# A change to a kernel

A Trainium2 kernel in raw Bass. Each change is traced through the code before it is run; then its result is given, and at the end why.

## The inputs

From the reference program:

~~~python
D_MODEL = 4096
BATCH = 1
SEQ = 256
DEPTH = 1
HEAD_DIM = 128
Q_BLOCK = 128
SUPER_LEN = 1024
ROPE_THETA = 10000.0
NORM_EPS = 1e-6
SB_HEADS = 4
DSA_HEADS = 4
DSA_KV_HEADS = 1
DSA_IDX_HEADS = 4
DSA_IDX_DIM = 64
DSA_TOPK = 256
NSA_HEADS = 4
NSA_KV_HEADS = 1
NSA_CMP_LEN = 32
NSA_CMP_STRIDE = 16
NSA_SLC_LEN = 32
NSA_N_SEL = 8
NSA_WINDOW = 512
NSA_FORCED_SCORE = 1e4
DIL_PATTERNS = ((128, 1), (512, 4), (2048, 16))
DIL_GROUPS = len(DIL_PATTERNS)
DIL_HEADS_PER_GROUP = 2
DIL_MAX_WINDOW = max(w for w, _ in DIL_PATTERNS)
N_BRANCHES = 4
GATE_RANK = 256
PEER_HEADS = 8
PEER_N_KEYS = 64
PEER_EXPERTS = PEER_N_KEYS ** 2
PEER_KEY_DIM = 128
PEER_TOPK = 16
SB_W = SB_HEADS * HEAD_DIM
DSA_Q_W = DSA_HEADS * HEAD_DIM
DSA_KV_W = DSA_KV_HEADS * HEAD_DIM
DSA_IQ_W = DSA_IDX_HEADS * DSA_IDX_DIM
NSA_Q_W = NSA_HEADS * HEAD_DIM
NSA_KV_W = NSA_KV_HEADS * HEAD_DIM
DIL_Q_W = DIL_GROUPS * DIL_HEADS_PER_GROUP * HEAD_DIM
DIL_KV_W = DIL_HEADS_PER_GROUP * HEAD_DIM
def setup_inputs(seed: int = 0) -> dict:
    key = jax.random.key(seed)
    ks = jax.random.split(key, 16)
    def nrm(k, shape, scale):
        return jax.random.normal(k, shape, jnp.float32) * scale
    return {
        'x': nrm(ks[0], (BATCH, SEQ, D_MODEL), 1.0),
        'norm_mix': 1.0 + nrm(ks[1], (DEPTH, D_MODEL), 0.02),
        'w_in': nrm(ks[2], (DEPTH, D_MODEL, IN_WIDTH), D_MODEL ** -0.5),
        'qk_gain': 1.0 + nrm(ks[3], (DEPTH, N_QK_GAINS, HEAD_DIM), 0.02),
        'nsa_pe': nrm(ks[4], (DEPTH, 2, NSA_CMP_LEN, HEAD_DIM), 0.1),
        'nsa_w1': nrm(ks[5], (DEPTH, 2, NSA_CMP_LEN, HEAD_DIM, HEAD_DIM), (NSA_CMP_LEN * HEAD_DIM) ** -0.5),
        'nsa_w2': nrm(ks[6], (DEPTH, 2, HEAD_DIM, HEAD_DIM), HEAD_DIM ** -0.5),
        'gate_down': nrm(ks[7], (DEPTH, D_MODEL, GATE_RANK), D_MODEL ** -0.5),
        'gate_up': nrm(ks[8], (DEPTH, N_BRANCHES, GATE_RANK, D_MODEL), GATE_RANK ** -0.5),
        'w_branch': nrm(ks[9], (DEPTH, BRANCH_WIDTH, D_MODEL), SB_W ** -0.5),
        'w_out': nrm(ks[10], (DEPTH, D_MODEL, D_MODEL), D_MODEL ** -0.5),
        'norm_ffn': 1.0 + nrm(ks[11], (DEPTH, D_MODEL), 0.02),
        'peer_wq': nrm(ks[12], (DEPTH, D_MODEL, PEER_HEADS * PEER_KEY_DIM), D_MODEL ** -0.5),
        'peer_subkeys': nrm(ks[13], (DEPTH, PEER_HEADS, 2, PEER_N_KEYS, PEER_KEY_DIM // 2), (PEER_KEY_DIM // 2) ** -0.5),
        'peer_u': nrm(ks[14], (DEPTH, PEER_EXPERTS, D_MODEL), D_MODEL ** -0.5),
        'peer_v': nrm(ks[15], (DEPTH, PEER_EXPERTS, D_MODEL), (PEER_HEADS * PEER_TOPK) ** -0.5),
    }
def setup_inputs(seed=0):
    import zlib
    import numpy as np
    out = dict(_drawn_inputs(seed))
    spreads = {}
    factors = {'norm_mix': 3.2, 'qk_gain': 8.0, 'nsa_pe': 3.708, 'norm_ffn': 23.199}
    for name, (base, spread) in spreads.items():
        noise = np.random.default_rng([zlib.crc32(name.encode()), seed]).standard_normal(out[name].shape)
        drawn = base * np.exp(spread * noise) if base else spread * noise
        out[name] = __import__('jax').numpy.asarray(drawn.astype(out[name].dtype))
    for name, factor in factors.items():
        out[name] = (out[name] * factor).astype(out[name].dtype)
    return out
~~~

## The kernel

This version passes the check below. Parts that the changes do not touch are left out, as marked.

~~~python
import numpy as np
import concourse.bass as bass
from concourse import mybir
F32 = mybir.dt.float32
F32R = mybir.dt.float32r
BF16 = mybir.dt.bfloat16
U32 = mybir.dt.uint32
ALU = mybir.AluOpType
ACT = mybir.ActivationFunctionType
AX = mybir.AxisListType.X
P = 128
S = 256
NT = S // P
D = 4096
KT = D // P
# ... lines 16 to 26 left out
NCOL = 5456
# ... lines 28 to 42 left out
RING = 4
LEAD = RING - 1
CPG = KT // 2
GRP = D // 512
MERGE = ("b", "c", "d", "a")
MIX_K = {"b": 4, "c": 4, "d": 2, "a": 4}
CH_MIX = NG1 * CPG
# ... lines 50 to 53 left out
CH_OUT = _c
CH_WQ = CH_OUT + GRP * CPG
CH_U = CH_WQ + 2 * CPG
CH_V = CH_U + GRP * CPG
CH_END = CH_V + GRP * CPG
# ... lines 59 to 65 left out
KB = 1024
# ... lines 67 to 72 left out
TURNS = [(52, 0, "i", (0, 1)), (53, 1, "i", (2, 3)), (54, 2, "i", (4,)),
         (61, 2, "b", (5, 6)), (62, 3, "b", (0, 1)), (64, 2, "b", (2, 3)), (65, 3, "b", (4,)),
         (104, 3, "c", (0, 1)), (106, 2, "c", (2, 3)), (107, 3, "c", (4, 5)),
         (144, 2, "d", (0, 1)), (146, 2, "d", (2, 3)), (148, 2, "d", (4, 5)), (150, 2, "d", (6, 7)),
         (182, 0, "a", (0, 1)), (183, 1, "a", (2, 3)), (184, 2, "a", (4, 5)), (185, 3, "a", (6, 7))]
Z_TURN = 152
# ... lines 79 to 85 stand in the diff
CMP_OUT = 95
PASSES = [("b", 0, 0), ("b", 1, 0),
          ("c", 0, 1), ("c", 0, 2), ("c", 0, 0), ("c", 1, 1), ("c", 1, 2), ("c", 1, 0),
          ("d", 0, 0), ("d", 1, 0)]
PASS_AT = (75, 82, 110, 117, 124, 131, 138, 145, 157, 165)
STICK_Z, STICK_SUM, STICK_V = (189, 205), (201, 218), (213, 225)
STICK_ABS, STICK_EXP, STICK_LN, STICK_EXPS, STICK_HI = (192, 208), (195, 210), (198, 213), (210, 222), (216, 228)
# ... lines 93 to 99 stand in the diff
UNITS = 4
STEPS = 5 * UNITS + 1
TURN_Q, COPY_Q, SCORE_K, COPY_K = 2, 6, 6, 10
# ... lines 103 to 105 left out
SCATTER_AT = PICKS_TURN + LEAD + 2
ROUND_AT = {SCATTER_AT + n + n // 11: n for n in range(ROUNDS)}
PUT_END = max(ROUND_AT) + LEAD + 1
WEIGH_AT = {max(PUT_END + 2 + q, CH_V + CPG // 2 + 3 + q - 14 if q >= 14 else 0): q for q in range(CPG)}
# ... lines 110 to 123 left out
def build(nc, io):
# ... lines 125 to 129 left out
    def at(name, shape, dt, off):
        return nc.alloc_sbuf_tensor_at(name, shape, dt, offset=off)
# ... lines 132 to 137 left out
    xt_hi = at("xt_hi", [P, KT, S], F32R, XT0)
    xt_lo = at("xt_lo", [P, KT, S], F32R, XT0 + 32 * KB)
# ... lines 140 to 142 left out
    xt_raw = at("xt_raw", [P, KT, S], F32, MG0)
    rows = at("rows", [P, NT, D], F32, MG0)
# ... lines 145 to 153 left out
    ident = const("ident", [P, P])
    g_mix = const("g_mix", [P, KT])
    g_ffn = const("g_ffn", [P, KT])
    small = const("small", [P, 320])
    PJ0 = cursor[0]
    proj = const("proj", [P, NT, NCOL])
    row = NCOL * 4
    def over(name, shape, col):
        first = PJ0 + col * 4 // 512 * 512
        second = PJ0 + (row + col * 4 + (0 if col else 511)) // 512 * 512
        return at(name + "_hi", shape, F32R, first), at(name + "_lo", shape, F32R, second)
    warm = at("warm", [P, 5 * P], BF16, PJ0)
# ... lines 166 to 171 stand in the diff
    dil = const("dil", [P, NT, 3, S])
    gate = at("gate", [P, 2, NT, 512], F32, tail0)
    rope = const("rope", [P, 3, NT, 64])
# ... lines 175 to 242 left out
    h_rows = at("h_rows", [P, NT, D], F32, PJ0)
    used = [0]
    def piece(n, parts=P):
# ... lines 246 to 255 left out
    side = nc.alloc_psum_tensor("side", [P, 4, 512], F32)
    def sems(*names):
        return [nc.alloc_semaphore(n) for n in names]
    raw_loaded = sems(*(f"raw_loaded{i}" for i in range(RING)))
    hi_ready, lo_ready, chunk_used = sems("hi_ready", "lo_ready", "chunk_used")
    warm_ready, zero_ready = sems("warm_ready", "zero_ready")
    bank_free = sems("bank_free0", "bank_free1")
    xt_loaded = sems(*(f"xt_loaded{i}" for i in range(CPG)))
    rows_loaded = sems(*(f"rows_loaded{i}" for i in range(2 * NT)))
    g_mix_loaded, ident_loaded, attn_loaded, x_loaded, dil_loaded = sems(
        "g_mix_loaded", "ident_loaded", "attn_loaded", "x_loaded", "dil_loaded")
    cmp_loaded = {n: nc.alloc_semaphore("cmp_loaded_" + n) for n in "abcd"}
# ... lines 268 to 274 stand in the diff
    z_turned, z_hi_done, z_lo_done = sems("z_turned", "z_hi_done", "z_lo_done")
    index_ready, index_read, nsa_gate_ready = sems("index_ready", "index_read", "nsa_gate_ready")
    scores_ready, row_max_ready, exp_ready = sems("scores_ready", "row_max_ready", "exp_ready")
    probs_ready, probs_turned, probs_copied = sems("probs_ready", "probs_turned", "probs_copied")
    pv_done, out_hi_done, out_lo_done = sems("pv_done", "out_hi_done", "out_lo_done")
    cmp_blocks, cmp_hidden, cmp_act, cmp_out = sems("cmp_blocks", "cmp_hidden", "cmp_act", "cmp_out")
    cmp_square, cmp_rstd, cmp_normed, cmp_turned, cmp_ready = sems(
        "cmp_square", "cmp_rstd", "cmp_normed", "cmp_turned", "cmp_ready")
    stick_scores, stick_soft, stick_masked = sems("stick_scores", "stick_soft", "stick_masked")
    stick_sums, stick_arg, stick_exp, stick_weights = sems("stick_sums", "stick_arg", "stick_exp", "stick_weights")
    stick_out, stick_hi, stick_lo = sems("stick_out", "stick_hi", "stick_lo")
    gate_used, pq_turned, pq_copied = sems("gate_used", "pq_turned", "pq_copied")
    key_scores, picks_shifted, picks_exp = sems("key_scores", "picks_shifted", "picks_exp")
# ... lines 288 to 293 stand in the diff
    gates_hi = nc.alloc_semaphore("gates_hi")
    h_stored, h_loaded, gates_put = sems("h_stored", "h_loaded", "gates_put")
    hot_c_ready, hot_q_ready, scattered = sems("hot_c_ready", "hot_q_ready", "scattered")
    wmat_ready, wmat_hi, wmat_lo = sems("wmat_ready", "wmat_hi", "wmat_lo")
    dve_chain, act_chain, pool_chain = sems("dve_chain", "act_chain", "pool_chain")
# ... lines 299 to 309 left out
    def flat(ap):
        return ap.rearrange("p a b -> p (a b)")
# ... lines 312 to 325 left out
    def mix_place(slot):
        for b in MERGE:
            per = 1 + MIX_K[b] // 2
            if MIX_CH[b] <= slot < MIX_CH[b] + GRP * per:
                return b, (slot - MIX_CH[b]) // per, (slot - MIX_CH[b]) % per
    def mix_end(b, n):
        return MIX_CH[b] + (n + 1) * (1 + MIX_K[b] // 2) - 1
# ... lines 333 to 342 stand in the diff
    MOVE_OUT = (BLOCK + 2, BLOCK + 3)
    MOVE_IN = BLOCK + 5
    with nc.Block() as block:
        @block.sync
        def _(sp):
            def load(src, slot, width, used_by=None):
                if used_by is not None:
                    sp.wait_ge(lo_ready, used_by)
                sp.dma_start(w_raw[:, slot, 0:width], src).then_inc(raw_loaded[slot], 16)
            def load_xt(c):
                sp.dma_start(xt_raw[:, 2 * c:2 * c + 2, :], io["xt"][:, 2 * c:2 * c + 2, :]).then_inc(xt_loaded[c], 16)
# ... lines 354 to 357 left out
            def in_tile(chunk, cols):
                return io["w_in"][bass.ds(chunk, 1)].rearrange("a p (j n) -> (a p) j n", j=2)[:, :, cols]
            def load_in(chunk, g, slot, used_by=None):
                if used_by is not None:
                    sp.wait_ge(lo_ready, used_by)
                into = w_raw[:, slot, 0:2 * in_width(g)].rearrange("p (j n) -> p j n", j=2)
                end = FIRST + SKEW * g
                if g:
                    sp.dma_start(into[:, :, 0:512 - end], in_tile(chunk - CPG, slice(end - SKEW, W1C)))\
# ... lines 367 to 372 stand in the diff
                    load_xt(c + 1)
            for c in range(CPG, 3 * CPG):
                load_in(c, c // CPG, c % RING, c - RING + 1)
                if 0 <= c - CPG - CONST_AT < len(constants):
                    name, t, loaded = constants[c - CPG - CONST_AT]
                    sp.dma_start(t[:], io[name]).then_inc(loaded, 16)
            for g in range(3, NG1):
                with sp.Fori(g * CPG // RING, (g + 1) * CPG // RING) as m:
                    for c in range(RING):
                        load_in(m * RING + c, g, c, m * RING + (c - RING + 1))
# ... lines 383 to 392 stand in the diff
                             h_rows[:, h, (GRP - 1) * 512:GRP * 512]).then_inc(last_stored, 16)
            sp.wait_ge(last_stored, 16 * NT)
        @block.tensor
        def _(pe):
            def products(parity, chunk, slot, lhs, k0, width, first, last):
# ... lines 398 to 407 left out
                mm.then_inc(chunk_used, 1)
            def first_products(chunk, slot, width):
# ... lines 410 to 413 left out
                for j in range(2):
                    pe.wait_ge(xt_hi_done, k0 + j + 1)
                    for h in range(NT):
                        pe.matmul(o[h], xt(k0 + j, h)[0], wh[j], start=k0 + j == 0, stop=False)
                for j in range(2):
                    pe.wait_ge(xt_lo_done, k0 + j + 1)
# ... lines 420 to 425 left out
                mm.then_inc(chunk_used, 1)
# ... lines 427 to 430 left out
            def branch_products(chunk, slot, lhs, k0, first, last, before):
# ... lines 432 to 446 left out
                mm.then_inc(chunk_used, 1)
            def xt(k, h):
# ... lines 449 to 458 left out
            def turn(n):
                s, b, br, blocks = TURNS[n]
                if br == "i":
                    pe.wait_ge(ident_loaded, 32)
# ... lines 463 to 467 left out
                else:
                    pe.wait_ge(heads_ready, "bcd".index(br) * NT + NT)
# ... lines 470 to 486 left out
            def turn_z():
                last = max(n for n, t in enumerate(TURNS) if t[0] < Z_TURN)
                pe.wait_ge(turned_copied, last + 1)
# ... lines 490 to 527 left out
            def cmp_turn():
                pe.wait_ge(cmp_normed, 1)
                pe.transpose(side[:, 2, 64:64 + NCMP], k_cmp[:], ident[0:NCMP, 0:NCMP]).then_inc(cmp_turned, 1)
# ... lines 531 to 596 left out
            def stick_cumulate(u):
                pe.wait_ge(stick_loaded, 48)
                pe.wait_ge(stick_masked, u + 1)
                if u:
                    pe.wait_ge(stick_lo, 1)
# ... lines 602 to 608 left out
            def stick_values(u):
                pe.wait_ge(stick_weights, u + 1)
                for r in range(2):
                    for s in range(2):
                        col = A_V + (2 * u + r) * HD
# ... lines 614 to 631 stand in the diff
                for r in range(2):
                    for h in range(NT):
                        mm = pe.transpose(side[:, n, r * S + h * P:r * S + (h + 1) * P],
                                          peer_q[:, h, (2 * n + r) * HD:(2 * n + r + 1) * HD], ident[:])
# ... lines 636 to 664 left out
            def between(s):
# ... lines 666 to 685 left out
                if s in STICK_Z:
                    stick_z_scores(STICK_Z.index(s))
                if s in STICK_SUM:
# ... lines 689 to 696 stand in the diff
                for n in range(2):
                    if s == CH_WQ + CPG * (n + 1) + SCORE_K:
                        score_keys(n)
# ... lines 700 to 704 left out
            for s in range(CH_MIX):
# ... lines 706 to 713 left out
            for s in range(CH_MIX, CH_OUT):
# ... lines 715 to 721 left out
                else:
                    if n == 0 and j == 1:
                        pe.wait_ge(out_lo_done, {"b": 2, "c": 4, "d": 6, "a": 6}[b])
                        if b == "a":
                            pe.wait_ge(stick_lo, 2)
                    branch_products(s, s % RING, by_tile(ot[b]), 2 * (j - 1), j == 1, j == MIX_K[b] // 2, before)
                between(s)
            for s in range(CH_OUT, CH_V):
# ... lines 730 to 733 left out
                if g in (0, GRP):
                    base_q = 0 if g == 0 else KT // 2
                    pe.wait_ge(xt_lo_done, KT + base_q + c + 1)
# ... lines 737 to 751 left out
            def last_products(parity, slot, k0):
                pe.wait_ge(lo_ready, CH_END)
                for h in range(NT):
# ... lines 755 to 761 left out
                    mm.then_inc(last_half if h == 0 else chunk_used, 1)
            outputs(0, 1)
            with pe.Fori(1, GRP // 2 - 1) as m:
                for k in range(2):
                    outputs(m, k)
            outputs(GRP // 2 - 1, 0)
            outputs(GRP // 2 - 1, 1, CPG - 1)
            last_products((GN_V + 1) % 2, (CPG - 1) % RING, KT - 2)
        @block.scalar
# ... lines 771 to 777 stand in the diff
                if not (isinstance(chunk, int) and chunk < RING):
                    act.wait_ge(chunk_used, chunk - (RING - 1))
                nc.scalar.activation(w_hi[:, slot, 0:width], w_raw[:, slot, 0:width], ACT.Copy).then_inc(hi_ready, 1)
# ... lines 781 to 787 stand in the diff
                    if i > 1:
                        act.wait_ge(squares_done, 4 + i - 1)
                    out = square[:, half]
                nc.scalar.activation(out, rows[:, h, half], ACT.Square, accum_out=ms[:, i:i + 1])\
                    .then_inc(squares_done, 1)
            def evacuate_in(g):
                act.wait_ge(chunk_used, g * CPG + CPG)
# ... lines 795 to 803 left out
            def copy_turned(n):
# ... lines 805 to 808 left out
                parts, w = 64 if br == "i" else P, len(blocks) * S
                nc.scalar.activation(flat(feat[br][0:parts, blocks[0]:blocks[-1] + 1, :]), side[0:parts, b, 0:w],
                                     ACT.Copy).then_inc(turned_copied, 1)
# ... lines 812 to 815 left out
            def nsa_gates():
                evacuated(act, 2)
                act.wait_ge(attn_loaded, 96)
# ... lines 819 to 829 left out
            def cmp_first(k):
# ... lines 831 to 834 left out
                nc.scalar.activation(flat(cmp_pc[k % 8][:, 0]), flat(cmp_raw[part]), ACT.Copy).then_inc(cmp_p1, 1)
# ... lines 836 to 886 left out
            def stick_out_hi(u):
                act.wait_ge(stick_out, u + 1)
                nc.scalar.activation(ot["a"][0][:, :, 2 * u:2 * u + 2, :],
                                     side[:, 2 * u, :].rearrange("p (r h t) -> p h r t", r=2, h=NT), ACT.Copy)\
                    .then_inc(stick_hi, 1)
            def gates(s, b, n):
                before = MERGE.index(b) * GRP + n
                act.wait_ge(chunk_used, s - LEAD + 1)
                if before >= 2:
                    act.wait_ge(gate_used, before - 1)
# ... lines 897 to 906 stand in the diff
                if k >= NX2:
                    act.wait_ge(chunk_used, CH_WQ)
                for j in range(2):
                    e = nc.scalar.activation(by_block(h_tile(k + j)[0]), row_part(q, j), ACT.Copy,
                                             scale=g_ffn[:, k + j:k + j + 1])
                e.then_inc(xt_hi_done, 1)
# ... lines 913 to 928 left out
            def rows_in(n):
                act.wait_ge(row_stored, 64 * (n + 1))
                if n:
                    act.wait_ge(xt_lo_done, KT + KT // 2 + 2 * n)
# ... lines 933 to 947 left out
            def queries(n):
                gn = GN_WQ + n
                act.wait_ge(rstd_ready, 2)
                act.wait_ge(chunk_used, CH_WQ + (n + 1) * CPG)
# ... lines 952 to 959 left out
            def copy_keys(n):
                act.wait_ge(key_scores, n + 1)
                for h in range(NT):
                    nc.scalar.activation(key_s[:, h, 4 * n:4 * n + 4].rearrange("p a b c -> p (a b c)"),
                                         side[:, 2 * n + h, :], ACT.Copy).then_inc(act_copied, 1)
# ... lines 965 to 968 left out
            def put_act(g):
                act.wait_ge(chunk_used, CH_U + (g + 1) * CPG)
# ... lines 971 to 977 left out
            def put_gates(n):
# ... lines 979 to 981 left out
                nc.scalar.activation(wmat[:, :, n * HOT:(n + 1) * HOT], put_part(n, 0), ACT.Copy)\
                    .then_inc(gates_hi, 1)
            def wmat_hi_part(q):
                act.wait_ge(wmat_ready, q + 1)
# ... lines 986 to 996 stand in the diff
                if s == FIRST_OUT:
                    evacuate_in(0)
                if s % CPG == LEAD and 2 <= s // CPG <= NG1:
                    evacuate_in(s // CPG - 1)
                for n, t in enumerate(TURNS):
                    if s == t[0] + LEAD:
                        copy_turned(n)
                if s == Z_TURN + LEAD:
# ... lines 1005 to 1022 left out
                if s in STICK_ABS:
                    stick_scale(STICK_ABS.index(s))
                if s in STICK_EXPS:
                    stick_exps(STICK_EXPS.index(s))
                if s in STICK_EXP:
                    stick_soft_exp(STICK_EXP.index(s))
                if s in STICK_LN:
                    stick_soft_ln(STICK_LN.index(s))
                if s in STICK_HI:
# ... lines 1032 to 1039 stand in the diff
                    if s == CH_WQ + CPG * (n + 1) + COPY_K:
                        copy_keys(n)
                for n in range(4):
                    if s == CH_WQ + CPG * (n // 2 + 1) + COPY_Q + n % 2:
                        copy_queries(n)
                if s >= CH_U + CPG and (s - CH_U) % CPG == LEAD:
                    put_act((s - CH_U) // CPG - 1)
                for ch0, take, bring in ((CH_OUT, rows_out, rows_in), (CH_U, act_out, act_in)):
                    n, at_slot = divmod(s - ch0 - CPG, CPG)
                    if 0 <= n < GRP and at_slot in MOVE_OUT:
# ... lines 1050 to 1063 left out
            act.wait_ge(g_mix_loaded, 16)
            for s in range(CH_V + CPG):
                if s < CPG:
                    act.wait_ge(xt_loaded[s], 16)
                    for k in (2 * s, 2 * s + 1):
                        nc.scalar.activation(xt_hi[:, k, :], xt_raw[:, k, :], ACT.Copy, scale=g_mix[:, k:k + 1])\
                            .then_inc(xt_hi_done, 1)
# ... lines 1071 to 1076 left out
        def _(dve):
            then = chain(dve, dve_chain)
            def lo(chunk, slot, width):
                dve.wait_ge(hi_ready, chunk + 1)
                nc.vector.tensor_tensor(w_lo[:, slot, 0:width], w_raw[:, slot, 0:width],
                                        w_hi[:, slot, 0:width].bitcast(F32), ALU.subtract).then_inc(lo_ready, 1)
# ... lines 1083 to 1085 left out
            def norm_piece(br, i):
# ... lines 1087 to 1092 left out
                if i < 2:
                    evacuated(dve, {"b": 2, "c": 4, "d": 7}[br])
                    dve.wait_ge(attn_loaded, 96)
# ... lines 1096 to 1099 left out
                    nc.vector.tensor_reduce(ms, tmp, AX, ALU.add).then_inc(head_ms_done, 1)
# ... lines 1101 to 1109 left out
                else:
# ... lines 1111 to 1117 left out
                    else:
# ... lines 1119 to 1121 left out
                        nc.vector.tensor_tensor(roped, roped, tmp, ALU.add).then_inc(heads_ready, 1)
# ... lines 1123 to 1160 left out
            def cmp_rest(k):
                dve.wait_ge(cmp_p1, k + 1)
                raw = flat(cmp_raw[CMP_PART[k]])
                nc.vector.tensor_tensor(raw, raw, flat(cmp_pc[k % 8][:, 0]), ALU.subtract).then_inc(cmp_r1, 1)
            def cmp_last(k):
                dve.wait_ge(cmp_p2, k + 1)
                nc.vector.tensor_tensor(flat(cmp_pc[k % 8][:, 2]), flat(cmp_raw[CMP_PART[k]]),
                                        flat(cmp_pc[k % 8][:, 1]), ALU.subtract).then_inc(cmp_split, 1)
# ... lines 1169 to 1174 left out
            def cmp_squares():
# ... lines 1176 to 1178 left out
                nc.vector.tensor_reduce(k_ms, k_sq[:], AX, ALU.add).then_inc(cmp_square, 1)
# ... lines 1180 to 1187 left out
            def mask_scores(i):
# ... lines 1189 to 1195 left out
                if br == "d":
                    dve.wait_ge(dil_loaded, 16)
# ... lines 1198 to 1239 left out
            def out_lo(i):
# ... lines 1241 to 1243 left out
                nc.vector.tensor_tensor(flat(ot[br][1][:, h]), side[:, 3, 0:MIX_K[br] * P],
                                        flat(ot[br][0][:, h]).bitcast(F32), ALU.subtract).then_inc(out_lo_done, 1)
# ... lines 1246 to 1253 left out
            def stick_mask(u):
                dve.wait_ge(stick_soft, u + 1)
                dve.wait_ge(stick_loaded, 48)
                sp = heads2(stick_l[u])
                then(nc.vector.scalar_tensor_tensor(out=sp, in0=heads2(stick_z[u]), scalar=0.0, in1=sp,
                                                    op0=ALU.max, op1=ALU.add))
                nc.vector.tensor_tensor(sp, sp, strict2, ALU.mult).then_inc(stick_masked, 1)
# ... lines 1261 to 1270 left out
            def stick_out_lo(u):
                dve.wait_ge(stick_hi, u + 1)
                nc.vector.tensor_tensor(ot["a"][1][:, :, 2 * u:2 * u + 2, :],
                                        side[:, 2 * u, :].rearrange("p (r h t) -> p h r t", r=2, h=NT),
                                        ot["a"][0][:, :, 2 * u:2 * u + 2, :].bitcast(F32), ALU.subtract)\
                    .then_inc(stick_lo, 1)
            def merge(s, b, n):
# ... lines 1278 to 1281 left out
                for h in range(NT):
                    if h == 0:
                        dve.wait_ge(branch_half, before + 1)
                    else:
                        dve.wait_ge(chunk_used, s - LEAD + 1)
                    dst = rows[:, h, n * 512:(n + 1) * 512] if b == MERGE[0] else gate[:, n % 2, h, :]
                    nc.vector.tensor_tensor(dst, acc[:, 0, h, :], gate[:, n % 2, h, :], ALU.mult)\
                        .then_inc(term_half if h == 0 else bank_free[0], 1)
                dve.wait_ge(bank_free[0], (GN_MIX + 1) // 2 + before + 1)
# ... lines 1291 to 1305 stand in the diff
                for j in range(2):
                    for h in range(NT):
                        hi, lo_ = (by_block(x)[:, h] for x in h_tile(k + j))
                        e = nc.vector.scalar_tensor_tensor(
                            out=lo_, in0=row_part(q, j)[:, h], scalar=g_ffn[:, k + j:k + j + 1],
                            in1=hi.bitcast(F32), op0=ALU.mult, op1=ALU.subtract)
                e.then_inc(xt_lo_done, 1)
# ... lines 1313 to 1325 left out
            def add_rows(g, ch0, parity, rows=rows):
                dve.wait_ge(chunk_used, g * CPG + (ch0 + CPG))
                for h in range(NT):
                    dst = rows[:, h, bass.ds(g * 512, 512)]
# ... lines 1330 to 1439 left out
            def copy_picks():
# ... lines 1441 to 1445 left out
                gate = side[:, 0:2, 2 * P:3 * P]
# ... lines 1447 to 1476 left out
            def add_gates(n):
                dve.wait_ge(gates_hi, n + 1)
                w = wmat[:, :, n * HOT:(n + 1) * HOT]
                nc.vector.tensor_tensor(w, put_part(n, 1), w, ALU.add).then_inc(gates_put, 1)
# ... lines 1481 to 1487 left out
            def wmat_lo_part(q):
                dve.wait_ge(wmat_hi, q + 1)
                if q == 4:
                    dve.wait_ge(chunk_used, CH_V)
                if q == 12:
                    dve.wait_ge(act_stored, 64 * GRP)
# ... lines 1494 to 1496 left out
            def between(s):
# ... lines 1498 to 1531 left out
                if s in STICK_MASK:
                    stick_mask(STICK_MASK.index(s))
                if s in STICK_ARG:
                    stick_args(STICK_ARG.index(s))
                if s in STICK_W_AT:
                    stick_weigh(STICK_W_AT.index(s))
                if s in STICK_LO:
# ... lines 1539 to 1546 stand in the diff
                    block_rows(OUT_OUT[s - 2])
                n, at_slot = divmod(s - CH_U - CPG, CPG)
# ... lines 1549 to 1556 stand in the diff
                if s == SOFTMAX_AT:
                    shift_picks()
                if s == SOFTMAX_AT + 2:
                    weigh_picks()
                if s == PICKS_TURN + LEAD + 1:
# ... lines 1562 to 1564 left out
                if s - LEAD - 1 in ROUND_AT:
                    add_gates(ROUND_AT[s - LEAD - 1])
                if s in WEIGH_AT:
                    weigh_act(WEIGH_AT[s])
# ... lines 1569 to 1575 stand in the diff
            nc.vector.memset(half_exp, -0.5).then_inc(half_ready, 1)
            dve.wait_ge(g_mix_loaded, 16)
            for s in range(CH_V + 2 * CPG):
                if s < CPG:
                    for k in (2 * s, 2 * s + 1):
                        dve.wait_ge(xt_hi_done, k + 1)
                        nc.vector.scalar_tensor_tensor(
                            out=xt_lo[:, k, :], in0=xt_raw[:, k, :], scalar=g_mix[:, k:k + 1],
                            in1=xt_hi[:, k, :].bitcast(F32), op0=ALU.mult, op1=ALU.subtract).then_inc(xt_lo_done, 1)
# ... lines 1585 to 1591 left out
            for h in range(NT):
                if h == 0:
                    dve.wait_ge(last_half, 1)
                else:
                    dve.wait_ge(chunk_used, CH_END)
                dst = h_rows[:, h, (GRP - 1) * 512:GRP * 512]
                nc.vector.tensor_tensor(dst, acc[:, (GN_V + GRP - 1) % 2, h, :], dst, ALU.add).then_inc(last_added, 1)
        @block.gpsimd
        def _(pool):
# ... lines 1601 to 1610 left out
            def branch_rstd(br):
                for h in range(NT):
                    pool.wait_ge(head_ms_done, "bcd".index(br) * NT + h + 1)
# ... lines 1614 to 1622 left out
            pool.wait_ge(chunk_used, CH_MIX)
            for s in range(NT):
                pool.dma_start(strict[:, s * S:S + s * P], io["strict"][:, s, s * P:S]).then_inc(stick_loaded, 16)
# ... lines 1626 to 1633 stand in the diff
            evacuated(pool, GN_WQ - 1)
            for h in range(NT):
                pool.wait_ge(chunk_used, CH_WQ + CPG * (h + 1))
# ... lines 1637 to 1644 stand in the diff
                               h_rows[:, :, n * 512:(n + 1) * 512]).then_inc(stored, 16)
            pool.wait_ge(stored, 16 * (GRP - 1))
def tiles(w, width):
# ... lines 1648 to 1650 left out
def kernel(x, norm_mix, w_in, qk_gain, nsa_pe, nsa_w1, nsa_w2, gate_down, gate_up, w_branch, w_out,
# ... lines 1652 to 1667 left out
    parts = []
    for b in (1, 2, 3, 0):
        gu, w = tiles(arr["gate_up"][0, b], 512), tiles(wb[b], 512)
        parts.append(np.concatenate([gu, w], axis=1).reshape(-1, P, 1024))
# ... lines 1672 to 1676 left out
    stream = np.concatenate(parts, axis=0)
# ... lines 1678 to 1712 left out
    io, maps = {}, {}
    for n, a in host.items():
        io[n] = nc.dram_tensor("in_" + n, a.shape, F32, kind="ExternalInput").ap()
        maps["in_" + n] = a
    out = nc.dram_tensor("out_h", (1, S, D), F32, kind="ExternalOutput").ap()
    io["h"] = nc.dram_tensor("h_rows_d", (P, NT, D), F32, kind="Internal").ap()
# ... lines 1719 to 1723 left out
~~~

## The check

Each version is built for the chip and then run in the instruction-level simulator with its race detector on. The run must end, and the outputs must be finite and agree with the reference within bounds. A version can fail by a data race, a semaphore race, a deadlock, NaN or inf, wrong values, a read of memory that it has not written, or a refusal by the build. The simulator fills memory that was never written with NaN and refuses most reads of bytes that still belong to an earlier tile.

## Change 1, to the kernel above

~~~diff
--- before.py
+++ after.py
@@ -79,7 +79,7 @@
 INDEX_AT = (57, 64)
 INDEX_READ = (61, 70)
 CMP_PART = (0, 1, 2, 3, 4, 5, 6, 7, 14, 15, 12, 13, 8, 9, 10, 11)
-CMP_LOAD = {29: "a", 31: "b", 34: "c", 46: "d"}
+CMP_LOAD = {30: "a", 32: "b", 34: "c", 46: "d"}
 CMP_SPLIT = [33 + 2 * k if k < 8 else 72 + 2 * (k - 8) for k in range(16)]
 CMP_B = 66
 CMP_HID = (69, 70, 83, 91)
@@ -93,7 +93,7 @@
 STICK_MASK, STICK_ARG, STICK_W_AT, STICK_LO = (200, 215), (204, 221), (212, 224), (218, 229)
 CONST_AT = 22
 WARM = 13
-ROWS_AT, SQUARES_X, FIRST_OUT = (16, 18, 20, 22), (19, 21, 23, 25), 28
+ROWS_AT, SQUARES_X, FIRST_OUT = (18, 20, 23, 25), (22, 24, 27, 29), 31
 SQUARES_H = (CH_WQ + 5, CH_WQ + 8, CH_WQ + 10, CH_WQ + 13)
 ROW_WIDTHS = ((0, 1, 16), (1, 2, 8), (3, 4, 4), (7, 8, 2), (15, 1, 1))
 NPAIR = sum(n * w for _, n, w in ROW_WIDTHS)
@@ -166,6 +166,10 @@
     ot = {b: over("ot_" + b, [P, NT, MIX_K[b], P], OUT_COL[b]) for b in MERGE}
     zt = over("zt", [P, NT, 2, P], D_Q + 512)
     tail0 = cursor[0]
+    mix_rows = at("mix_rows", [P, 4, 4, NT, 32], F32, PJ0 + row)
+    mix_blk = [at(f"mix_blk{i}", [P, 4, 256], F32, PJ0 + 4 * i * KB) for i in range(2)]
+    mix_t = [at(f"mix_t{i}", [P, 4, 2, 2, NT, 32], F32, (PJ0 + row + 4 * KB, tail0 + 8 * KB)[i]) for i in range(2)]
+    mix_d = [nc.dram_tensor(f"mix_blocks{i}", (4, 32, 4, 256), F32, kind="Internal").ap() for i in range(2)]
     causal = const("causal", [P, NT, S])
     cmp_bp = at("cmp_bp", [P, 2, 32, 3, NCMP], BF16, cursor[0])
     cmp_zero = at("cmp_zero", [P, P], BF16, cursor[0] + 2 * 32 * 3 * NCMP * 2)
@@ -268,7 +272,7 @@
     cmp_p1, cmp_r1, cmp_p2, cmp_split, cmp_summed = sems("cmp_p1", "cmp_r1", "cmp_p2", "cmp_split", "cmp_summed")
     stick_loaded, subkeys_loaded, iotas_loaded, stored = sems(
         "stick_loaded", "subkeys_loaded", "iotas_loaded", "stored")
-    xt_hi_done, xt_lo_done, xt_turned = sems("xt_hi_done", "xt_lo_done", "xt_turned")
+    xt_hi_done, xt_lo_done = sems("xt_hi_done", "xt_lo_done")
     squares_done, rstd_ready, half_ready = sems("squares_done", "rstd_ready", "half_ready")
     head_ms_done, head_rstd_done, heads_ready = sems("head_ms_done", "head_rstd_done", "heads_ready")
     turned, turned_copied = sems("turned", "turned_copied")
@@ -288,6 +292,8 @@
     picks_ready, picks_turned, picks_copied = sems("picks_ready", "picks_turned", "picks_copied")
     act_copied, = sems("act_copied")
     act_blocked, act_stored, act_moved = sems("act_blocked", "act_stored", "act_moved")
+    mix_blocked, = sems("mix_blocked")
+    mix_stored, mix_moved = sems("mix_stored0", "mix_stored1"), sems("mix_moved0", "mix_moved1")
     row_copied, row_blocked, row_stored, row_moved = sems("row_copied", "row_blocked", "row_stored", "row_moved")
     branch_half, term_half = sems("branch_half", "term_half")
     last_half, last_added, last_stored = sems("last_half", "last_added", "last_stored")
@@ -333,10 +339,13 @@
     MIX_OUT = {mix_end(b, n) + LEAD: (b, n) for b in MERGE for n in range(GRP)}
     GATE_OUT = {MIX_CH[b] + n * (1 + MIX_K[b] // 2) + LEAD: (b, n) for b in MERGE for n in range(GRP)}
     OUT_OUT = {CH_OUT + (n + 1) * CPG + LEAD: n for n in range(GRP)}
-    XT_TURN, ROW_HI = {}, {}
+    MIX_BLOCK = {mix_end("a", n) + LEAD + 1: n for n in range(GRP)}
+    MIX_STORE = {mix_end("a", n) + LEAD + 5 + i: (n, (2 * i, 2 * i + 1)) for n in range(GRP) for i in range(2)}
+    MIX_LOAD = {mix_end("a", n) + LEAD + 8: n for n in range(GRP)}
+    MIX_HI = {mix_end("a", n) + LEAD + 7: n for n in range(GRP)}
+    ROW_HI = {}
     for n in range(GRP):
         for j in range(2):
-            XT_TURN[mix_end("a", n) + LEAD + 2 + j] = 2 * n + j
             at_slot = {NX2 // 4: CH_WQ + LEAD, GRP - 1: CH_WQ + 11}.get(n, CH_OUT + (n + 1) * CPG + LEAD + 9)
             ROW_HI[at_slot + j] = 2 * GRP + 2 * n + j
     BLOCK = LEAD + 1
@@ -367,6 +376,7 @@
                         .then_inc(raw_loaded[slot], 16)
                 sp.dma_start(into[:, :, in_width(g) - end:], in_tile(chunk, slice(0, end)))\
                     .then_inc(raw_loaded[slot], 16)
+            load_xt(0)
             for c in range(CPG):
                 load_in(c, 0, c % RING, c - RING + 1 if c >= RING else None)
                 if c + 1 < CPG:
@@ -383,10 +393,33 @@
                 if g == 6:
                     sp.wait_ge(cmp_hidden, 4)
                     sp.dma_start(dil[:], io["dil"]).then_inc(dil_loaded, 16)
-            with sp.Fori(0, (CH_END - CH_MIX) // RING) as g:
-                for c in range(RING):
-                    load(io["stream"][bass.ds(g * RING + c, 1)].rearrange("a p n -> (a p) n"), c, 1024,
-                         g * RING + (CH_MIX + c - RING + 1))
+            def stream(first, last):
+                with sp.Fori((first - CH_MIX) // RING, (last - CH_MIX) // RING) as g:
+                    for c in range(RING):
+                        load(io["stream"][bass.ds(g * RING + c, 1)].rearrange("a p n -> (a p) n"), c, 1024,
+                             g * RING + (CH_MIX + c - RING + 1))
+            def mix_store(n, parts):
+                sp.wait_ge(mix_blocked, n + 1)
+                if n >= 2:
+                    sp.wait_ge(mix_moved[n % 2], 16 * (n // 2))
+                for a in parts:
+                    sp.dma_start(mix_d[n % 2][:, :, a].rearrange("b i x -> i b x"), mix_blk[n % 2][32 * a:32 * a + 32])\
+                        .then_inc(mix_stored[n % 2], 16)
+            def mix_load(n):
+                sp.wait_ge(mix_stored[n % 2], 64 * (n // 2 + 1))
+                if n >= 2:
+                    sp.wait_ge(xt_lo_done, KT + 2 * (n - 1))
+                sp.dma_start(mix_t[n % 2][:].rearrange("p a q k h j -> p (a q k h j)"),
+                             mix_d[n % 2].rearrange("b i a x -> (b i) (a x)")).then_inc(mix_moved[n % 2], 16)
+            first, last = min(MIX_STORE) // RING * RING, -(-(max(MIX_LOAD) + 1) // RING) * RING
+            stream(CH_MIX, first)
+            for s in range(first, last):
+                load(io["stream"][s - CH_MIX], s % RING, 1024, s - RING + 1)
+                if s in MIX_STORE:
+                    mix_store(*MIX_STORE[s])
+                if s in MIX_LOAD:
+                    mix_load(MIX_LOAD[s])
+            stream(last, CH_END)
             for h in range(NT):
                 sp.wait_ge(last_added, h + 1)
                 sp.dma_start(io["out"][:, h, (GRP - 1) * 512:GRP * 512],
@@ -614,18 +647,6 @@
                         mm = pe.matmul(side[:, 2 * u, r * S + s * P:(r + 1) * S], proj[:, s, col:col + HD],
                                        stick_e[u][:, r, s * S:S + s * P], start=(s == 0), stop=(s == 1))
                 mm.then_inc(stick_out, 1)
-            def turn_rows(q):
-                pe.wait_ge(gate_used, 3 * GRP + q // 2 + 1)
-                if q < 4:
-                    pe.wait_ge(stick_lo, 2)
-                if q >= 4:
-                    pe.wait_ge(xt_lo_done, KT + q - 3)
-                k = 2 * q
-                for j in range(2):
-                    for h in range(NT):
-                        mm = pe.transpose(side[:, q % 4, j * S + h * P:j * S + (h + 1) * P],
-                                          rows[:, h, (k + j) * P:(k + j + 1) * P], ident[:])
-                mm.then_inc(xt_turned, 1)
             def turn_queries(n):
                 evacuated(pe, GN_WQ + n // 2)
                 pe.wait_ge(xt_lo_done, 2 * KT)
@@ -689,8 +710,6 @@
                     stick_cumulate(STICK_SUM.index(s))
                 if s in STICK_V:
                     stick_values(STICK_V.index(s))
-                if s in XT_TURN:
-                    turn_rows(XT_TURN[s])
                 for n in range(4):
                     if s == CH_WQ + CPG * (n // 2 + 1) + TURN_Q + n % 2:
                         turn_queries(n)
@@ -771,7 +790,6 @@
         def _(act):
             then = chain(act, act_chain)
             act.dma_start(g_mix[:], io["g_mix"]).then_inc(g_mix_loaded, 16)
-            act.dma_start(xt_raw[:, 0:2, :], io["xt"][:, 0:2, :]).then_inc(xt_loaded[0], 16)
             nc.scalar.preload_act_table(ACT.Sigmoid)
             def hi(chunk, slot, width, m4):
                 act.wait_ge(raw_loaded[slot], raw_parts(m4) * 16)
@@ -781,7 +799,7 @@
             def squares(i, ms):
                 h, half = i // 2, slice((i % 2) * 2048, (i % 2) * 2048 + 2048)
                 if ms is ms_x:
-                    act.wait_ge(rows_loaded[i], 16)
+                    act.wait_ge(rows_loaded[i], 32)
                     out = rows[:, h, half]
                 else:
                     evacuated(act, GN_WQ - 1)
@@ -897,10 +915,13 @@
                 for h in range(NT):
                     e = nc.scalar.activation(gate[:, n % 2, h, :], acc[:, 1, h, :], ACT.Sigmoid)
                 e.then_inc(bank_free[1], 1)
-            def rows_hi(q):
-                act.wait_ge(xt_turned, q + 1)
-                nc.scalar.activation(flat(xt_hi[:, 2 * q:2 * q + 2, :]), side[:, q % 4, :], ACT.Copy)\
-                    .then_inc(xt_hi_done, 1)
+            def mix_hi(n):
+                act.wait_ge(mix_moved[n % 2], 16 * (n // 2 + 1))
+                for j in range(2):
+                    k = 4 * n + 2 * j
+                    nc.scalar.activation(
+                        xt_hi[:, k:k + 2, :].rearrange("p k (h a j) -> p k h a j", h=NT, a=4),
+                        mix_t[n % 2][:, :, j].rearrange("p a k h j -> p k h a j"), ACT.Copy).then_inc(xt_hi_done, 1)
             def h_hi(q):
                 n, k = (q - KT // 2) // 2, 2 * (q - KT // 2)
                 act.wait_ge(row_moved, 16 * (n + 1))
@@ -986,11 +1007,12 @@
                 nc.scalar.activation(flat(xt_hi[:, 2 * q:2 * q + 2, :]), flat(wmat[:, 2 * q:2 * q + 2, :]), ACT.Copy)\
                     .then_inc(wmat_hi, 1)
             def between(s):
-                if s in ROWS_AT:
-                    i = ROWS_AT.index(s)
-                    part = slice((i % 2) * 2048, (i % 2) * 2048 + 2048)
-                    act.wait_ge(xt_lo_done, KT)
-                    act.dma_start(rows[:, i // 2, part], io["x"][:, i // 2, part]).then_inc(rows_loaded[i], 16)
+                for half in range(2):
+                    if s - half in ROWS_AT:
+                        i = ROWS_AT.index(s - half)
+                        part = slice((i % 2) * 2048 + half * 1024, (i % 2) * 2048 + half * 1024 + 1024)
+                        act.wait_ge(xt_lo_done, KT)
+                        act.dma_start(rows[:, i // 2, part], io["x"][:, i // 2, part]).then_inc(rows_loaded[i], 16)
                 for at_slots, ms in ((SQUARES_X, ms_x), (SQUARES_H, ms_h)):
                     if s in at_slots:
                         squares(at_slots.index(s), ms)
@@ -1032,8 +1054,8 @@
                     stick_out_hi(STICK_HI.index(s))
                 if s in GATE_OUT:
                     gates(s, *GATE_OUT[s])
-                if s - LEAD in XT_TURN:
-                    rows_hi(XT_TURN[s - LEAD])
+                if s in MIX_HI:
+                    mix_hi(MIX_HI[s])
                 for n in range(2):
                     if s == CH_WQ + CPG * (n + 1) + LEAD:
                         queries(n)
@@ -1291,15 +1313,29 @@
                 if b == MERGE[0]:
                     dve.nop().then_inc(gate_used, 1)
                 else:
-                    for h in range(NT):
-                        dst = rows[:, h, n * 512:(n + 1) * 512]
-                        e = nc.vector.tensor_tensor(dst, dst, gate[:, n % 2, h, :], ALU.add)
+                    if b == "a":
+                        for h in range(NT):
+                            term = rows[:, h, n * 512:(n + 1) * 512].rearrange("p (k b j) -> p k b j", b=4, j=32)
+                            e = nc.vector.tensor_tensor(
+                                mix_rows[:, :, :, h, :].rearrange("p b k j -> p k b j"), term,
+                                gate[:, n % 2, h, :].rearrange("p (k b j) -> p k b j", b=4, j=32), ALU.add)
+                    else:
+                        term = rows[:, :, n * 512:(n + 1) * 512]
+                        e = nc.vector.tensor_tensor(term, term, gate[:, n % 2], ALU.add)
                     e.then_inc(gate_used, 1)
-            def rows_lo(q):
-                dve.wait_ge(xt_hi_done, KT + q + 1)
-                nc.vector.tensor_tensor(flat(xt_lo[:, 2 * q:2 * q + 2, :]), side[:, q % 4, :],
-                                        flat(xt_hi[:, 2 * q:2 * q + 2, :]).bitcast(F32), ALU.subtract)\
-                    .then_inc(xt_lo_done, 1)
+            def block_mix(n):
+                dve.wait_ge(gate_used, 3 * GRP + n + 1)
+                if n >= 2:
+                    dve.wait_ge(mix_stored[n % 2], 64 * (n // 2))
+                nc.vector.transpose(mix_blk[n % 2][:].rearrange("p b x -> p (b x)"),
+                                    mix_rows[:].rearrange("p b k h j -> p (b k h j)")).then_inc(mix_blocked, 1)
+            def mix_lo(n):
+                for j in range(2):
+                    k = 4 * n + 2 * j
+                    dve.wait_ge(xt_hi_done, KT + 2 * n + j + 1)
+                    out, hi = (x[:, k:k + 2, :].rearrange("p k (h a j) -> p k h a j", h=NT, a=4) for x in (xt_lo, xt_hi))
+                    nc.vector.tensor_tensor(out, mix_t[n % 2][:, :, j].rearrange("p a k h j -> p k h a j"),
+                                            hi.bitcast(F32), ALU.subtract).then_inc(xt_lo_done, 1)
             def h_lo(q):
                 dve.wait_ge(xt_hi_done, KT + q + 1)
                 k = 2 * (q - KT // 2)
@@ -1539,8 +1575,10 @@
                     stick_out_lo(STICK_LO.index(s))
                 if s in MIX_OUT:
                     merge(s, *MIX_OUT[s])
-                if s - LEAD - 1 in XT_TURN:
-                    rows_lo(XT_TURN[s - LEAD - 1])
+                if s in MIX_BLOCK:
+                    block_mix(MIX_BLOCK[s])
+                if s - 1 in MIX_HI:
+                    mix_lo(MIX_HI[s - 1])
                 if s - 1 in ROW_HI:
                     h_lo(ROW_HI[s - 1])
                 if s - 2 in OUT_OUT:
@@ -1549,8 +1587,7 @@
                 if 0 <= n < GRP and at_slot == BLOCK:
                     block_act(n)
                 if s in OUT_OUT:
-                    if OUT_OUT[s] == 0:
-                        dve.wait_ge(x_loaded, 16)
+                    dve.wait_ge(x_loaded, 16 * (OUT_OUT[s] + 1))
                     add_rows(OUT_OUT[s], CH_OUT, (GN_OUT + OUT_OUT[s]) % 2)
                 if RANK_AT <= s < SOFTMAX_AT:
                     rank((s - RANK_AT) // STEPS, (s - RANK_AT) % STEPS)
@@ -1569,7 +1606,7 @@
                 if s in WMAT_LO_AT:
                     wmat_lo_part(WMAT_LO_AT[s])
                 if s == CH_V + CPG + LEAD:
-                    dve.wait_ge(h_loaded, 16)
+                    dve.wait_ge(h_loaded, 64)
                     add_rows(0, CH_V, GN_V % 2, h_rows)
             nc.vector.memset(warm[:], 0.0).then_inc(warm_ready, 1)
             nc.vector.memset(cmp_zero[:], 0.0).then_inc(zero_ready, 1)
@@ -1626,8 +1663,12 @@
             pool.dma_start(tri[:], io["tri"]).then_inc(stick_loaded, 16)
             pool.wait_ge(gate_used, len(MERGE) * GRP)
             pool.dma_start(iotas[:], io["iotas"]).then_inc(iotas_loaded, 16)
-            pool.wait_ge(xt_turned, KT // 2)
-            pool.dma_start(rows[:], io["x"]).then_inc(x_loaded, 16)
+            for i in range(2):
+                pool.wait_ge(mix_moved[i], 16 * (GRP // 2))
+            for n in range(GRP):
+                pool.wait_ge(chunk_used, CH_OUT + 2 + 12 * n)
+                pool.dma_start(rows[:, :, n * 512:(n + 1) * 512], io["x"][:, :, n * 512:(n + 1) * 512])\
+                    .then_inc(x_loaded, 16)
             pool.wait_ge(chunk_used, CH_WQ)
             pool.dma_start(subkeys[:], io["subkeys"]).then_inc(subkeys_loaded, 16)
             row_rstd(rstd_h, ms_h, 8)
@@ -1637,8 +1678,11 @@
                 pool.dma_start(io["h"][:, h, :], rows[:, h, :]).then_inc(h_stored, 16)
             pool.wait_ge(chunk_used, CH_V)
             pool.wait_ge(h_stored, 32)
-            pool.dma_start(h_rows[:], io["h"]).then_inc(h_loaded, 16)
-            pool.wait_ge(h_loaded, 16)
+            for q in range(4):
+                pool.wait_ge(chunk_used, CH_V + 3 * q)
+                pool.dma_start(h_rows[:, :, q * 1024:(q + 1) * 1024], io["h"][:, :, q * 1024:(q + 1) * 1024])\
+                    .then_inc(h_loaded, 16)
+            pool.wait_ge(h_loaded, 64)
             for n in range(GRP - 1):
                 pool.wait_ge(bank_free[(GN_V + n) % 2], (GN_V + n) // 2 + 1)
                 pool.dma_start(io["out"][:, :, n * 512:(n + 1) * 512],
~~~

### Trace

1. The hunks, in diff order.
 - Slots: `CMP_LOAD` a and b go to 30 and 32; `ROWS_AT`, `SQUARES_X` and `FIRST_OUT` move later.
 - Tiles: new `mix_rows`, `mix_blk` x2, `mix_t` x2 (4 KiB each) over `proj` and the tail, and DRAM `mix_d` x2.
 - Semaphores: `xt_turned` goes; `mix_blocked`, `mix_stored` x2 and `mix_moved` x2 arrive.
 - Tables: `XT_TURN` goes; `MIX_BLOCK`, `MIX_STORE`, `MIX_LOAD` and `MIX_HI` arrive.
 - sync: `load_xt(0)` moves here; the stream loop is split around stores and loads.
 - tensor: `turn_rows` (four `side` banks) goes.
 - scalar: rows arrive in halves, wait 32; `mix_hi` replaces `rows_hi`.
 - vector: the `a` merge writes `mix_rows`; `block_mix` and `mix_lo` replace `rows_lo`; `x_loaded` is awaited for every group, `h_loaded` at 64.
 - gpsimd: x arrives in eight pieces on `x_loaded`, h in four on `h_loaded`.

2. Rows halves. `if s - half in ROWS_AT` gives slots 18/19, 20/21, 23/24 and 25/26. Columns for i=1 are 2048..3071 and 3072..4095; i=3 is the same for h=1. Each `rows_loaded[i]` receives exactly 32 and `squares` waits 32, the full total. Squares at 22, 24, 27 and 29 follow the issues. `evacuate_in(0)` at 31 precedes chunk 32, the next user of bank 0. `load_xt(0)` still gives `xt_loaded[0]` its 16. The body of the `CMP_LOAD` loads is left out, though "a" at 30 still follows the last squares at 29.

3. Placement. `mix_blk` covers `PJ0`..+8 KiB; `mix_rows` and `mix_t[0]` cover the same 8 KiB of the second row. Do they hit live `ot_a` or `zt`? `OUT_COL` and the column constants are left out. `gate` is 8 KiB from `tail0`; causal (2 KiB) plus dil (6 KiB) fill that; `rope` and unseen constants follow under `mix_t[1]`. The deciding lines are left out. The older `proj` readers finish first: PE waits `stick_lo` 2 before branch a, and the merge waits for that PE chunk.

4. Layout. `mix_rows` at partition 32a+i, free (b,k,h,j), holds row h*128+32a+i and feature n*512+k*128+32b+j. The Trainium skill says the Vector transpose works on 32x32 blocks, so `mix_blk[32a+j, b, (k h i)]` results. The store `mix_d[:, :, a].rearrange("b i x -> i b x")` has shape [32,4,256], equal to its source. The load to partition (b i), free (a x), makes partition 32b+j the feature. `mix_t[:, :, j]` gives a,k,h,j, and xt's `(h a j)` is the sequence row. Chunk pair k=4n+2j equals 2q for q=2n+j. Values agree.

5. Operand dimensions. `mix_lo` writes five-name patterns. In `mix_t` the steps are k 64, h 32, a 256, j 1, so k and h fold to one dim of four, leaving three free dims; the xt side is contiguous. The merge output has three free dims, k 64, b 256, j 1. All are SBUF F32, so nothing illegal is shown.

6. Slots. With `CH_MIX`=176, the mix chunks are 24+24+16+24=88, so `CH_OUT`=264 and the ends of a are E=242+3n. `block_mix` runs at E+4, stores at E+8 and E+9, load at E+11, `mix_hi` at E+10, `mix_lo` at E+11 on vector. `first`=248 and `last`=276, both whole rings; the Fori indices and the explicit `io["stream"][s - CH_MIX]` cover every chunk once.

7. Deadlock? For n=0, scalar at 252 waits for the load that sync issues at 253. Before it sync needs `lo_ready` 250, chunks up to 249, already converted. Sync at 250 waits `mix_blocked` 1, from vector slot 246. For n=2, sync at 259 waits `xt_lo_done` KT+2, from vector slot 253. For n=7, load at 274 waits KT+12, from n=5 at vector slot 268. PE chunk 264+c needs pair c; c=15 needs vector slot 274 while its chunk is 279. No cycle.

8. Mix semaphores. Store n+2 waits `mix_moved` for n, and load n waited `mix_stored` 64*(n//2+1), so each parity semaphore has one generation in flight. n=6 waits 256 with exactly 4*64 issued. `block_mix(n)` waits for stores of n-2 before overwriting the block. `mix_rows` is rewritten by merge n+1 after `block_mix(n)` on the same engine; the skill calls the Vector queue strict FIFO, and the next op starts after the pipe empties. What orders the two is that merge n+1, before it writes `mix_rows`, waits for the `bank_free[0]` increment of its own product, issued after `block_mix(n)`; so the intended write-after-read order holds there.

9. Removed PE waits. `turn_rows` carried `gate_used`, `stick_lo` and `xt_lo_done` for the `side` banks; nothing now writes those banks there. The xt overwrite is ordered by `mix_moved`, which descends from `gate_used` and then `chunk_used` past `CH_MIX`.

10. h pieces. Four DMAs on `h_loaded`, 16 each; both waits ask 64, the whole total. No partial count is consulted.

11. x pieces. Pool runs `pool.wait_ge(chunk_used, CH_OUT + 2 + 12 * n)` then a DMA with `.then_inc(x_loaded, 16)`. Issues occur at `chunk_used` 266, 278, 290, ..., 350. Vector runs `dve.wait_ge(x_loaded, 16 * (OUT_OUT[s] + 1))` at slots 283, 299, ..., 395. Is piece 0 known complete before piece 1 is issued? Piece 1 needs only `chunk_used` 278 and nothing on `x_loaded`; the first wait sits at slot 283, later than that. PE chunks 264 to 277 do not read `rows`. So pieces 0 and 1 can both be in flight when the wait for 16 stands.

12. Middle and last trips. Piece 4 is issued at 314, its wait for 80 is at slot 347, and piece 5 is issued at 326, piece 6 at 338. The last wait, 128, is a full total, but the seven before it are partial. Does one Pool queue order them? The Trainium skill says a DMA's +16 comes from up to 16 engines that finish independently, that two in-flight DMAs sharing a semaphore can pass the wait early, and that issuing on the same queue does not order completion. So the wait for 16 can be met by increments of piece 0 mixed with piece 1, and no line closes it. The old code had one DMA and one wait.

13. Contrast inside the code: `xt_loaded`, `raw_loaded`, `rows_loaded` and the new parity pairs each isolate a generation; `x_loaded` does not.

14. Weighing. Numeric layout, the ring loop and slot order hold. Hidden overlay addresses remain a lesser risk. The structural fault is `x_loaded`: piece 1's increments are unordered against the wait for 16 on every schedule, though actual early passage is only possible. The forecast is a semaphore race reported at the first `x_loaded` wait.

Verdict before the run: it fails with a semaphore race (chance of passing: 15 in 100).

### Result

The version failed with a semaphore race.

~~~text
SemaphoreRace: DVE (I-15418) waits for semaphore $134 x_loaded >= 16, which can be met by Pool (I-17311) (incremented it to 16) and also by Pool (I-17313) (incremented it to 32): on hardware the wait may pass after either.
~~~

## Trying a fix

Steps 11 and 12 found this: the DVE wait for `x_loaded` >= 16 is that of group 0, and the two Pool instructions are pieces 0 and 1. A repair can order each piece's increments after the previous pieces' full count; a Pool wait covers all eight. No other printed place slips likewise.

~~~diff
--- before.py
+++ after.py
@@ -1668,4 +1668,6 @@
             for n in range(GRP):
                 pool.wait_ge(chunk_used, CH_OUT + 2 + 12 * n)
+                if n:
+                    pool.wait_ge(x_loaded, 16 * n)
                 pool.dma_start(rows[:, :, n * 512:(n + 1) * 512], io["x"][:, :, n * 512:(n + 1) * 512])\
                     .then_inc(x_loaded, 16)
~~~

Piece n is now issued only after 16 * n has arrived, so its increments come after those that every earlier vector wait counted. The new waits depend only on DMAs already issued by Pool, so they add no cycle, and no count or tile changes. The remaining risk is a fault that this message hid, above all in the overlays of `mix_rows`, `mix_blk` and `mix_t`, whose neighbours are left out. That keeps the chance below certainty. Chance of passing: 83 in 100.

The patched version passed the check.

The pass confirms that the Pool wait cures the `x_loaded` fault; the patched version was not run on a chip. The full change is kept. What it gives up is overlap: two pieces of x can no longer be in flight together, and Pool holds its later work until the earlier piece has landed. Separate semaphores would not need that order. The overlays, named as the remaining risk, raised nothing in the simulator. The printed lines show no other place to mend.

## Why change 1 failed

For a wait for at least a count, an increment that it did not count is safe when it is ordered after the wait, or after the increments that the wait counted. The DMA page of the Trainium skill gives the reason: the engines of one DMA finish independently, so a later DMA on the semaphore can fill an earlier one's count. Before the change a single DMA met a single wait for its whole total, so no other increment existed.

The result on a chip could be wrong: `add_rows` could read bytes of `rows` that have not landed, and the skill page records stale partitions from this pattern on trn2. This kernel was not run on a chip.

The trace in hindsight. Steps 11 and 12 decided it, and their slots and counts recount correctly, as do 242+3n, 248, 276, KT+12 and 256 in steps 6 to 8.

Three statements are false, and none bears on the verdict. Step 5 says that all the operands are F32, but `xt_hi` and `xt_lo` are declared F32R; `mix_lo` views only `hi` as F32. Step 9 says that the `gate_used` wait of `turn_rows` was there for the `side` banks, but it ordered the transposes after the merge that wrote the `rows` they read. Step 8 says "the next op starts after the pipe empties" without condition; the Vector page adds that a next op that is not held starts earlier.

Steps 2 and 3 rested on left-out lines: the body of the `CMP_LOAD` loads, `OUT_COL` and the constants under `mix_t[1]`. The patched version keeps those lines, so the simulator raised nothing on overlays, layout or operand dimensions; that says nothing of the chip. No second fault was named.

To carry over. When one DMA is split into several on one semaphore, check each wait below the full total: unless the next piece is issued only after that wait has passed or the pieces that the wait counts are known complete, the count does not name a piece.
